# A change to a kernel

A Trainium2 kernel in raw Bass. Each change is traced through the code before it is run; then its result is given, and at the end why.

## The inputs

From the reference program:

~~~python
D_MODEL = 1024
BATCH = 1
SEQ = 128
DEPTH = 2
DEC_BATCH = 1
DEC_SEQ = 512
PAST_LEN = 128
GRID_W = 64
N_HEADS = 8
HEAD_DIM = 64
W_ATT = N_HEADS * HEAD_DIM
NA_ROWS = 8
NA_COLS = 16
NA_SPAN = 2 * NA_COLS
ROPE_BASE = 10000.0
Q_BLOCK = 128
W_CONV = 512
CONV_K = 31
W_POOL = 512
POOL_WINDOWS = (2, 4, 8, 16)
POOL_GROUP = W_POOL // len(POOL_WINDOWS)
W_SGU = 512
SGU_GROUPS = 4
SGU_GROUP_W = W_SGU // SGU_GROUPS
SGU_CHUNK = 128
N_BRANCH = 4
BRANCH_W = 512
N_EXPERTS = 16
EC_CAPACITY = 2
D_EXPERT = 1024
EPS = 1e-6
NEG_INF = -1e30
IN_SIZES = (W_ATT, W_ATT, W_ATT, 2 * W_CONV, W_POOL, W_SGU, W_SGU, N_BRANCH * D_MODEL)
D_IN = sum(IN_SIZES)
IN_SPLITS = tuple(int(s) for s in np.cumsum(IN_SIZES)[:-1])
kernel_name = "hybrid_diffusion_parallel_mixer_step"
_drawn_inputs = setup_inputs
def setup_inputs(seed: int = 0) -> dict:
    key = jax.random.key(seed)
    ks = iter(jax.random.split(key, 40))
    nrm = lambda shape, s: jax.random.normal(next(ks), shape, jnp.float32) * s
    D = D_MODEL
    return {
        'x_prompt': nrm((BATCH, SEQ, D), 1.0),
        'x_sample': nrm((DEC_BATCH, DEC_SEQ, D), 1.0),
        'cache_k': nrm((DEC_BATCH, DEPTH, N_HEADS, PAST_LEN, HEAD_DIM), 1.0),
        'cache_v': nrm((DEC_BATCH, DEPTH, N_HEADS, PAST_LEN, HEAD_DIM), 1.0),
        'c': nrm((DEC_BATCH, D), 1.0),
        'c_ctx': nrm((D,), 1.0),
        'w_ada': nrm((DEPTH, D, 6 * D), 0.5 * D ** -0.5),
        'b_ada': nrm((DEPTH, 6 * D), 0.02),
        'norm1_g': 1.0 + nrm((DEPTH, D), 0.02),
        'w_in': nrm((DEPTH, D, D_IN), D ** -0.5),
        'rpb': nrm((DEPTH, N_HEADS, 2 * NA_ROWS - 1, 2 * NA_COLS - 1), 0.1),
        'conv_w': nrm((DEPTH, CONV_K, W_CONV), CONV_K ** -0.5),
        'conv_b': nrm((DEPTH, W_CONV), 0.02),
        'conv_ln_g': 1.0 + nrm((DEPTH, W_CONV), 0.02),
        'conv_ln_b': nrm((DEPTH, W_CONV), 0.02),
        'pool_w': nrm((DEPTH, len(POOL_WINDOWS), POOL_GROUP, POOL_GROUP), POOL_GROUP ** -0.5),
        'pool_scale': 1.0 + nrm((DEPTH, W_POOL), 0.02),
        'sgu_ln_g': 1.0 + nrm((DEPTH, W_SGU), 0.02),
        'sgu_ln_b': nrm((DEPTH, W_SGU), 0.02),
        'sgu_w': nrm((DEPTH, SGU_GROUPS, SGU_CHUNK, SGU_CHUNK), SGU_CHUNK ** -0.5),
        'sgu_b': 1.0 + nrm((DEPTH, SGU_GROUPS, SGU_CHUNK), 0.02),
        'w_branch': nrm((DEPTH, N_BRANCH, BRANCH_W, D), BRANCH_W ** -0.5),
        'w_out': nrm((DEPTH, D, D), D ** -0.5),
        'norm2_g': 1.0 + nrm((DEPTH, D), 0.02),
        'w_router': nrm((DEPTH, D, N_EXPERTS), D ** -0.5),
        'w1': nrm((DEPTH, N_EXPERTS, D, D_EXPERT), D ** -0.5),
        'w3': nrm((DEPTH, N_EXPERTS, D, D_EXPERT), D ** -0.5),
        'w2': nrm((DEPTH, N_EXPERTS, D_EXPERT, D), D_EXPERT ** -0.5),
        'final_g': 1.0 + nrm((D,), 0.02),
    }
def setup_inputs(seed=0):
    import zlib
    import numpy as np
    out = dict(_drawn_inputs(seed))
    spreads = {}
    factors = {'cache_k': 3.915,
     'cache_v': 3.288,
     'norm1_g': 2.902,
     'rpb': 8.0,
     'conv_b': 7.116,
     'conv_ln_g': 8.0,
     'conv_ln_b': 21.395,
     'pool_scale': 8.0,
     'sgu_ln_g': 8.0,
     'sgu_ln_b': 8.0,
     'sgu_b': 8.0,
     'norm2_g': 6.863,
     'final_g': 7.448}
    for name, (base, spread) in spreads.items():
        noise = np.random.default_rng([zlib.crc32(name.encode()), seed]).standard_normal(out[name].shape)
        drawn = base * np.exp(spread * noise) if base else spread * noise
        out[name] = __import__('jax').numpy.asarray(drawn.astype(out[name].dtype))
    for name, factor in factors.items():
        out[name] = (out[name] * factor).astype(out[name].dtype)
    return out
~~~

## The kernel

This version passes the check below. Parts that the changes do not touch are left out, as marked.

~~~python
from contextlib import ExitStack
import numpy as np
import concourse.bass as bass
from concourse import mybir
F32 = mybir.dt.float32
U32 = mybir.dt.uint32
I32 = mybir.dt.int32
ALU = mybir.AluOpType
ACT = mybir.ActivationFunctionType
AX = mybir.AxisListType.X
P = 128
LAYERS = 2
D = 1024
KC = D // P
LAT, CTX = 512, 128
TOK = LAT + CTX
# ... lines 17 to 20 left out
GRID_W, ROWS, COLS = 64, LAT // 64, 16
BW = 512
BC = BW // P
# ... lines 24 to 30 left out
NE = 16
CAPL, CAPC = 2 * LAT // NE, 2 * CTX // NE
CAP = CAPL + CAPC
HELPED = 48
HALVES = 2 * NE
EPS = 1e-6
NEG = -1e30
SLOTS = 3
# ... lines 39 to 43 left out
WIDE = 48
# ... lines 45 to 55 left out
PAIRED = ("pool", "u", "q", "k", "val")
PROJ = 2 * len(PAIRED)
MIX_ORDER = []
GATE_PAIRS = KC // 2 * 4
HK = KC // 2
for _l in range(LAYERS):
    _order = [("ada", _n) for _n in range(ADA_EARLY[0])] if _l == 0 else []
    for _name in PHASES:
        _n = ada_phase(_l, _name)
        _order += [(_name, 0)] if (_l, _name) != (0, "conv0") else []
        _order += [("ada", _n)] if _n is not None else []
    _order.insert(ADA_EARLY[0] if _l == 0 else 0, ("sums", 0))
    _order += [("pair", _p) for _p in range(GATE_PAIRS)]
    MIX_ORDER.append(_order + [("out", 0), ("out", 1)])
NEXT_ADA = [("ada", _n) for _n in range(ADA_EARLY[1])]
EXP_BLOCKS = 6
FIRST_BLOCKS, LOOP_BLOCKS, LAST_BLOCKS = 4, 3 * (HALVES - 2), 2
SLOT_OF, FILL_OF, MIX_AT, EXP_AT, BLOCK_AT = [], [], [], [], [{}, {}]
# ... lines 74 to 81 stand in the diff
        return n % SLOTS
    return 2 if (l, n) == (0, 4) else {5: 2, 6: 0, 7: 2, 8: 0, 9: 2, 10: 0, 11: 2}.get(n, 0)
def take(slot, l=None, block=None):
    if block:
        BLOCK_AT[l][block] = len(SLOT_OF)
    FILL_OF.append(SLOT_OF.count(slot))
    SLOT_OF.append(slot)
for _l in range(LAYERS):
    MIX_AT.append(len(SLOT_OF))
    for _n, _b in enumerate(MIX_ORDER[_l]):
        if _b[0] in PHASE_SLOT:
            _slot = PHASE_SLOT[_b[0]]
        elif _b[0] == "ada":
            _slot = ada_slot(_l, _b[1])
        else:
            _slot = SUM_SLOT if _b[0] == "sums" or _b == ("out", 0) else PAIR_SLOTS[_l][0 if _b[0] == "out" else _b[1] % 2]
        take(_slot, _l, _b)
# ... lines 99 to 107 stand in the diff
    return k // 2 + 1 if (l, norm) == (0, 0) else 4 + 2 * l + norm
SQUARES = [("in", 0), ("conv", 0), ("mix", 0), ("in", 1), ("conv", 1), ("mix", 1), ("in", 2)]
SQ_AT, ADD_AT, NORM_AT = {}, {}, {}
_sq = _add = _norm = 0
for _key in SQUARES:
    SQ_AT[_key], ADD_AT[_key] = _sq, _add
    _later = _key[0] == "in" and _key[1]
    _sq += 0 if _later else BC if _key[0] == "conv" else KC
    _add += 0 if _later else 3 if _key[0] == "conv" else KC - 1
    if _key[0] != "conv":
        NORM_AT[_key] = _norm
        _norm += 1
PER_LAYER = dict(
    x_stored=16, x_back=16, params_in=16, cache_in=32, pads_zero=1,
    tile_done=13, conv_sig=8, conv_in=8, pool_in=8, u_ready=4, zv_ready=5, q_in=8, k_in=8, v_in=8,
    conv_summed=1, conv_mean=1, conv_centred=8, conv_var=1, conv_norm=6, conv_ready=4,
    pool_d=4, poolw_done=4, pool_ready=8, sgu_norm=5, sgu_mixed=4, sgu_ready=4, turned=8, roped=8,
    v_turned=5, v_tok=5, prob_pad=1, bias_built=24,
    s_done=20, s_ready=40, p_exp=40, p_norm=40, p_turned=40, pt_ready=40, o_done=20, o_ready=8,
    h_sum=4, h_third=1, sum_ready=104, gate_step=182, gate_copy=104, gate_sum=104, gate_sig=32, br_done=8, br_terms=12, br_sums=48, br_step=84, br_copy=48, br_sum=48, br_read=32, br_used=24, out_done=8, ctx_out_done=2, x_mixed=8, xc_mixed=2, ctx_squared=2, ctx_norm_sum=1, ctx_var=1, ctx_root=1, xc_norm=1, hc_act=4, hc_pool=4,
    logits=2, logit_rows=2, logit_turned=2, logit_sub=2, aff_exp=2, aff_ready=2, aff_turned=2, aff_copied=2,
    gates_laid=1,
    xs_first=3, xs_parked=15, xs_ready=15, a_done=32, b_done=32, b_used=32, sil_ready=32, act_ready=32,
    gates_wide=1, index_ready=9, y_done=32, y_copied=33, y_scaled=32, y_added=15, y_helped=1, x_ready=2, sq_act=5, sq_dve=3, sq_pool=1, sq_sum=1)
def _layout(parts):
    at, out = 0, {}
# ... lines 134 to 137 left out
PAR, NPAR = _layout([("b_ada", 48), ("g1", KC), ("g2", KC), ("conv_b", BC), ("conv_g", BC),
                     ("conv_beta", BC), ("pool_scale", BC), ("conv_w", BC * TAPS), ("router", KC * NE),
# ... lines 140 to 147 left out
def step_kernel(nc, a):
    with ExitStack() as ctx:
        def sb(name, n):
            return ctx.enter_context(nc.sbuf_tensor(name, [P, n], F32))
        def sem(name):
            return ctx.enter_context(nc.semaphore(name))
        ring = sb("ring", SLOTS * 4096)
        region_x = sb("region_x", KC * TOK)
        hT = sb("hT", KC * TOK)
        region_m = sb("region_m", KC * TOK)
        region_b = sb("region_b", 3 * BC * TOK + BC * 656)
        region_r = sb("region_r", 7168)
        params = sb("params", NPAR)
        consts = sb("consts", NCON)
        sq = sb("sq", 2 * 656)
        sig = sb("sig", 2 * TOK)
        rstd = sb("rstd", 656)
        mod = sb("mod", 96)
# ... lines 166 to 171 stand in the diff
        def con(name, n):
            return consts[:, CON[name]:CON[name] + n]
        x = region_m[:, :].rearrange("p (k t) -> p k t", k=KC)
        h = hT[:, :].rearrange("p (k t) -> p k t", k=KC)
        ones, ident, perm = con("ones", P), con("ident", P), con("perm", P)
        cosT, sinT = con("cos", LAT), con("sin", LAT)
        mod3 = mod[:, :].rearrange("p (c g) -> p c g", g=2)
        msc = mscale[:, :].rearrange("p (n k g) -> p n k g", n=2, g=2)
        sq2 = sq[:, :].rearrange("p (b t) -> p b t", b=2)
        sig2 = sig[:, :].rearrange("p (b t) -> p b t", b=2)
        br_att = region_b[:, 0:2560].rearrange("p (c t) -> p c t", c=BC)
        br_pool = region_b[:, 2560:5120].rearrange("p (c t) -> p c t", c=BC)
        br_sgu = region_b[:, 5120:7680].rearrange("p (c t) -> p c t", c=BC)
        br_conv = region_b[:, 7680:7680 + BC * 656].rearrange("p (c t) -> p c t", c=BC)
        YP = CPAD + LAT + CPAD + CTX + CPAD
        ypad = region_b[:, 0:BC * YP].rearrange("p (b t) -> p b t", b=BC)
        vT = br_att
        first_block = region_x[:, 1024:5120]
        ada_row = region_x[:, 0:1024].rearrange("p (b n) -> p b n", b=2)
        ada_row_next = region_x[:, 4096:5120].rearrange("p (b n) -> p b n", b=2)
        mod_next = sig[:, 0:96].rearrange("p (c g) -> p c g", g=2)
        ada_part = small[:, 80:112].rearrange("p (m g c) -> p m g c", m=4, g=4)
        zp = region_r[:, 0:4 * PLEN].rearrange("p (c t) -> p c t", c=BC)
        zp_flat = region_r[:, 0:4 * PLEN]
        psum_a = region_r[:, 4 * PLEN:5 * PLEN]
        psum_b = region_r[:, 5 * PLEN:6 * PLEN]
# ... lines 198 to 200 left out
        k_rot = region_r[:, 0:2048].rearrange("p (c t) -> p c t", c=PAIRS)
        val = region_r[:, 2048:4608].rearrange("p (t c) -> p t c", t=TT)
        ck = region_r[:, 4608:5120].rearrange("p (c t) -> p c t", c=PAIRS)
        cv = region_r[:, 5120:5632]
        bias_m = region_r[:, 5632:7168].rearrange("p (b v s) -> p b v s", b=2, v=3)
        bias_w = rstd[:, 0:ROWS * WIDE].rearrange("p (r s) -> p r s", r=ROWS)
# ... lines 207 to 210 left out
        h_sums = ring[:, SUM_SLOT * 4096:SUM_SLOT * 4096 + 3 * HK * HALF].rearrange("p (s k t) -> p s k t", s=3, k=HK)
# ... lines 212 to 216 left out
        br_terms = region_b[:, 2560:4480].rearrange("p (s k t) -> p s k t", s=3, k=BK)
        branch = [region_b[:, 4480:5120], params[:, PAR["sgu_g"] + TOK:PAR["sgu_g"] + 2 * TOK]]
# ... lines 219 to 228 left out
        proj_sums = [region_x[:, 1024 + b * 512:1024 + (b + 1) * 512].rearrange("p (k n) -> p k n", k=HK) for b in range(3)]
# ... lines 230 to 233 left out
        def proj_block(l, q):
            return BLOCK_AT[l][PAIRED[q // 2], 0]
        def proj_weights(l, q):
            at = SLOT_OF[proj_block(l, q)] * 4096
            return ring[:, at:at + 4096].rearrange("p (k n) -> p k n", k=KC)[:, :, q % 2 * 2 * P:(q % 2 + 1) * 2 * P]
        def pair_weights(l, p):
            at = PAIR_SLOTS[l][p % 2] * 4096
            return ring[:, at:at + 2048].rearrange("p (k n) -> p k n", k=KC), \
                ring[:, at + 2048:at + 3072].rearrange("p (k n) -> p k n", k=BC)
        gv = region_x[:, 2560:5120].rearrange("p (t c) -> p t c", t=TT)
        mixed = region_x[:, 1920:2560]
        ctx_sq = sig[:, 128:128 + KC * CTX].rearrange("p (k t) -> p k t", k=KC)
        nmax, rsum, rinv = small[:, 0:2], small[:, 2:4], small[:, 4:6]
        stats6 = small[:, 8:38].rearrange("p (t s) -> p t s", t=TT)
        stats2 = small[:, 38:48].rearrange("p (t s) -> p t s", t=TT)
# ... lines 249 to 260 stand in the diff
        GATE_BANKS = [(PS[1][:, 1, 0:6 * CAP], 0, 6), (PS[3][:, 0, 0:6 * CAP], 6, 6), (PS[3][:, 1, 0:4 * CAP], 12, 4)]
        gates_laid = sq[0:NE, 0:NE * CAP].rearrange("p (e c) -> p e c", e=NE)
        x_sq = region_x[:, :].rearrange("p (k t) -> p k t", k=KC)
        logit_flat = region_r[:, 1664:2304]
        affW = region_r[0:NE, 640:1280]
        best = region_r[0:NE, 1280:1280 + CAP]
        aff = rstd[:, 0:80].rearrange("p (t e) -> p t e", t=TT)
        best_raw = region_r[0:NE, 1536:1536 + CAP].bitcast(U32)
        index = region_r[0:NE, 1536:1536 + CAP].bitcast(I32)
        rt_max, rt_sum = small[:, 56:61], small[:, 61:66]
        slot_loaded = [sem(f"slot_loaded{i}") for i in range(len(slots))]
        slot_used = [sem(f"slot_used{i}") for i in range(len(slots))]
        x_in = [sem("x_in0"), sem("x_in1")]
        start_in, mod_in, consts_in, first_in = sem("start_in"), sem("mod_in"), sem("consts_in"), sem("first_in")
        cond_in, cond_ready = sem("cond_in"), sem("cond_ready")
        stored, kv_stored, bias_in = sem("stored"), sem("kv_stored"), sem("bias_in")
        out_ready = sem("out_ready")
        names = """x_stored x_back params_in cache_in dve_step pool_step
            squared square_used norm_sum var_ready root_ready xr_ready h_ready hc_ready ada_rows ada_row_in ada_turned ada_part_in ada_half mod_sum mod_ready
            tile_done conv_sig conv_in pool_in u_ready zv_ready q_in k_in v_in
            pads_zero conv_summed conv_mean conv_centred conv_var conv_norm conv_ready
            pool_d poolw_done pool_ready sgu_norm sgu_mixed sgu_ready turned roped
            v_turned v_tok prob_pad bias_built
            s_done s_ready p_exp p_norm p_turned pt_ready o_done o_ready
            h_sum h_third sum_ready gate_step gate_copy gate_sum gate_sig br_done br_terms br_sums br_step br_copy br_sum br_read br_used out_done ctx_out_done x_mixed xc_mixed ctx_squared ctx_norm_sum ctx_var ctx_root xc_norm hc_act hc_pool
            logits logit_rows logit_turned logit_sub aff_exp aff_ready aff_turned aff_copied
            gates_laid
            xs_first xs_parked xs_ready a_done b_done b_used sil_ready act_ready
            gates_wide index_ready y_done y_copied y_scaled y_added y_helped x_ready sq_act sq_dve sq_pool sq_sum""".split()
        S = {n: sem(n) for n in names}
        block = ctx.enter_context(nc.Block())
        def linker(eng, own):
            n = {}
            def inc(ins, name=own, by=1):
                n[name] = n.get(name, 0) + by
                ins.then_inc(S[name], by)
                return n[name]
            def link(ins, name=own):
                eng.wait_ge(S[name], inc(ins, name))
            return link, inc
        def needs(eng, l):
            def need(name, n):
                eng.wait_ge(S[name], l * PER_LAYER[name] + n)
            return need
        @block.sync
        def _(sp):
            def load(n, src):
                s = SLOT_OF[n]
                sp.wait_ge(slot_used[s], FILL_OF[n] + 1)
                sp.dma_start(slots[s][:, 0:src.shape[1]], src).then_inc(slot_loaded[s], 16)
            for half in range(2):
                at = slice(half * KC * TOK // 2, (half + 1) * KC * TOK // 2)
                sp.dma_start(region_m[:, at], a["x0"][:, at]).then_inc(x_in[half], 16)
            for slot in range(len(slots)):
                sp.sem_inc(slot_used[slot], 1)
            for l in range(LAYERS):
                need = needs(sp, l)
                def expert_block(n):
                    if n < FIRST_BLOCKS:
                        return a["w_first"][l, n]
                    n -= FIRST_BLOCKS
# ... lines 322 to 354 stand in the diff
            sp.wait_ge(stored, 16 * KC)
            sp.wait_ge(kv_stored, 2 * 16 * LAYERS)
        @block.tensor
        def _(pe):
            pending = []
            def mm(*args, **kw):
                ins = pe.matmul(*args, **kw)
                if pending:
                    ins.then_inc(slot_used[pending.pop(0)], 1)
                return ins
            def weights(n, turns=0):
                s = SLOT_OF[n]
                pe.wait_ge(slot_loaded[s], 16 * (FILL_OF[n] + 1 + turns))
                return slots[s].rearrange("p (k n) -> p k n", k=KC)
            def read(n):
                pending.append(SLOT_OF[n])
# ... lines 371 to 376 left out
            def norm_sum(key):
# ... lines 378 to 385 left out
                need = needs(pe, key[1] - 1)
                for step, (name, n, k) in enumerate((("sq_dve", 1, 5), ("sq_act", 3, 2), ("sq_pool", 1, 1), ("sq_sum", 1, 7))):
# ... lines 388 to 395 left out
            def layer(l):
                need = needs(pe, l)
                block_at = BLOCK_AT[l]
# ... lines 399 to 422 left out
                def ada_rows(l, n, ps):
                    w = weights(BLOCK_AT[l]["ada", n])
# ... lines 425 to 432 left out
                    read(BLOCK_AT[l]["ada", n])
# ... lines 434 to 480 left out
                if l:
                    read(block_at["conv0", 0])
# ... lines 483 to 490 left out
                read(block_at["conv1", 0])
# ... lines 492 to 546 left out
                for q, phase in ((0, "pool"), (2, "u")):
# ... lines 548 to 552 left out
                    read(block_at[phase, 0])
# ... lines 554 to 567 left out
                read(block_at["v", 0])
# ... lines 569 to 584 left out
                def turn(name, src, m, n):
# ... lines 586 to 588 left out
                    else:
                        need("conv_norm", 2)
# ... lines 591 to 622 left out
                read(block_at["q", 0])
# ... lines 624 to 631 left out
                read(block_at["k", 0])
# ... lines 633 to 639 left out
                read(block_at["val", 0])
                units = attention_units()
                pair_scores = PS[2][:, 0, :], PS[3][:, 1, :]
                def scores(u):
# ... lines 644 to 653 left out
                    if cb is None:
# ... lines 655 to 667 left out
                def turn_probs(u, hb):
# ... lines 669 to 671 left out
                    for i, (c0, _, _) in enumerate(key_chunks(units[u][1])):
                        last = pe.transpose(PS[2][:, 1, i * P:(i + 1) * P], prob[:, hb, c0:c0 + P], ident)
                    last.then_inc(S["p_turned"], 1)
                def weigh_values(u):
# ... lines 676 to 679 left out
                    if cb is None and m + 1 < PAIRS:
                        need("s_ready", 2 * u + 3)
                    chunks = key_chunks(cb)
                    for i, (_, n, src) in enumerate(chunks):
                        for hb in range(2):
                            rows, cols = slice(hb * HD, (hb + 1) * HD), slice((2 * m + hb) * HD, (2 * m + hb + 1) * HD)
                            out = PS[2][rows, 0, 384:512] if cb is None else PS[3][rows, 0, cb * P:(cb + 1) * P]
# ... lines 687 to 750 left out
                for p in range(GATE_PAIRS):
                    n, i, q = GATE_ORDER[p // 4], 2 * p, p + PROJ
                    weights(block_at["pair", p])
# ... lines 754 to 788 left out
                    if p == GATE_PAIRS - 1:
                        read(sums)
# ... lines 791 to 810 left out
                    if p < GATE_PAIRS - 2:
                        read(block_at["pair", p])
                read(block_at["pair", GATE_PAIRS - 2])
                read(block_at["pair", GATE_PAIRS - 1])
# ... lines 815 to 832 left out
                for m in range(KC):
# ... lines 834 to 840 left out
                    if m % 4 == 3:
                        last.then_inc(S["ctx_out_done"], 1)
                        read(block_at["out", m // 4])
# ... lines 844 to 852 left out
                def logits(where, chunks):
                    b, at = (0, slice(0, LAT)) if where == "lat" else (1, slice(LAT, TOK))
                    for k in chunks:
# ... lines 856 to 859 left out
                        router = PAR["router"] + k * NE
# ... lines 861 to 879 left out
                def turn_affinities(part):
                    need("aff_ready", part)
                    turn_tokens(part == 1, lambda t: aff[:, t, :], NE, "aff_turned")
# ... lines 883 to 895 left out
                a_ps, b_ps = PS[0][:, 0, 0:HC], PS[0][:, 1, 0:HC]
                y_ps = PS[1][:, 0, 0:HC]
                def spread_gates():
                    need("gates_laid", 1)
                    if l + 1 < LAYERS:
                        pe.wait_ge(S["ada_part_in"], ADA_BLOCKS * (l + 1) + ADA_EARLY[l + 1])
                    for ps, e, n in GATE_BANKS:
                        last = pe.matmul(ps, ones[0:NE, :], sq[0:NE, e * CAP:(e + n) * CAP], start=True, stop=True)
                    last.then_inc(S["gates_wide"], 1)
                def expert_block(n, turns, ps, moving, done):
                    w = weights(EXP_AT[l] + n, turns)
                    for m in range(4):
                        for k in range(KC):
                            for at in range(0, P, WCOLS):
                                z = (m, k, at) == (3, KC - 1, P - WCOLS)
                                ins = (pe.matmul if z else mm)(
                                    ps[at:at + WCOLS, m * CAP:(m + 1) * CAP],
                                    w[:, k, m * P + at:m * P + at + WCOLS], moving[:, k, :],
                                    start=k == 0, stop=k == KC - 1, tile_position=(0, at))
                    ins.then_inc(S[done], 1)
                    read(EXP_AT[l] + n)
                def up_blocks(i, n, turns, first):
                    if not first:
                        need("sil_ready", i)
                    expert_block(n, turns, a_ps, xs, "a_done")
                    if not first:
                        need("b_used", i)
                    expert_block(n + 1, turns, b_ps, xs, "b_done")
                def down_block(i, n, turns):
                    need("y_copied", i - 1)
                    need("act_ready", i - 1)
                    expert_block(n, turns, y_ps, act, "y_done")
                need("xs_first", 3)
                up_blocks(0, 0, 0, True)
                spread_gates()
                up_blocks(1, 2, 0, False)
                with pe.Fori(1, NE) as e:
                    need("xs_ready", e)
                    up_blocks(2 * e, FIRST_BLOCKS, e - 1, False)
                    down_block(2 * e, FIRST_BLOCKS + 2, e - 1)
                    up_blocks(2 * e + 1, FIRST_BLOCKS + 3, e - 1, False)
                    down_block(2 * e + 1, FIRST_BLOCKS + 5, e - 1)
                for b in range(LAST_BLOCKS):
                    need("y_copied", HALVES - 1 + b)
                    need("act_ready", HALVES)
                    expert_block(FIRST_BLOCKS + LOOP_BLOCKS + b, 0, y_ps, act, "y_done")
# ... lines 942 to 946 left out
        @block.scalar
        def _(sc):
# ... lines 949 to 961 left out
            def modulate(l, norm, chunks=range(KC)):
                at = KC * NORM_AT["mix" if norm else "in", l]
                for k in chunks:
                    sc.wait_ge(S["mod_ready"], mods(l, norm, k))
                    sc.wait_ge(S["xr_ready"], at + k + 1)
                    if k < ACT_CHUNKS:
                        sc.activation(h[:, k, LAT:TOK], h[:, k, LAT:TOK], ACT.Identity, scale=msc[:, norm, k, 1:2],
                                      bias=mod3[:, 24 * norm + k, 1:2])
                    sc.activation(h[:, k, 0:LAT], h[:, k, 0:LAT], ACT.Identity, scale=msc[:, norm, k, 0:1],
                                  bias=mod3[:, 24 * norm + k, 0:1]).then_inc(S["h_ready"], 1)
# ... lines 972 to 980 left out
            def layer(l):
                need = needs(sc, l)
# ... lines 983 to 1074 left out
                def conv_roots():
                    need("conv_norm", 2)
                    sc.activation(rstd[:, 0:CLEN], rstd[:, 0:CLEN], ACT.Sqrt).then_inc(S["root_ready"], 1)
                def conv_silu(c):
                    need("conv_norm", 2 + c + 1)
                    for t0, at, n in ((0, 0, LAT), (LAT, CCTX, CTX)):
                        last = sc.activation(br_conv[:, c, t0:t0 + n], br_conv[:, c, at:at + n], ACT.Silu,
                                             scale=par("conv_g", BC)[:, c:c + 1],
                                             bias=par("conv_beta", BC)[:, c:c + 1])
# ... lines 1084 to 1140 left out
                def exp_scores(u, hb):
                    need("s_ready", 2 * u + hb + 1)
                    lo = 320 if units[u][1] is None else 64
                    sc.activation(prob[:, hb, lo:448], prob[:, hb, lo:448], ACT.Exp,
                                  bias=nmax[:, hb:hb + 1], accum_out=rsum[:, hb:hb + 1]).then_inc(S["p_exp"], 1)
# ... lines 1146 to 1245 left out
                for k in range(KC):
                    sc.wait_ge(S["mod_ready"], mods(l, 1, k))
                    sc.wait_ge(S["xr_ready"], KC * NORM_AT["mix", l] + k + 1)
                    sc.activation(h[:, k, 0:LAT], h[:, k, 0:LAT], ACT.Identity, scale=msc[:, 1, k, 0:1],
                                  bias=mod3[:, 24 + k, 0:1]).then_inc(S["h_ready"], 1)
# ... lines 1251 to 1257 left out
                for k in range(4):
                    sc.activation(h[:, k, LAT:TOK], h[:, k, LAT:TOK], ACT.Identity, scale=msc[:, 1, k, 1:2],
                                  bias=mod3[:, 24 + k, 1:2]).then_inc(S["hc_act"], 1)
# ... lines 1261 to 1269 left out
                def silu(i):
                    need("a_done", i + 1)
                    if i >= 2:
                        need("act_ready", i // 2 * 2)
                    sc.activation(sil[i % 2], PS[0][:, 0, 0:HC], ACT.Silu).then_inc(S["sil_ready"], 1)
                def next_slots(e, c0, c1):
                    if e < NE:
                        return take_slots(nc, sc, mybir.EngineType.Activation, index, e, h, xs_next, c0, c1)
                next_slots(1, 0, CAP // 2)
                silu(0)
                next_slots(1, CAP // 2, CAP).then_inc(S["xs_parked"], 1)
                silu(1)
                for e in range(1, NE):
                    if e < NE - 1:
                        need("xs_ready", e)
                        next_slots(e + 1, 0, CAP // 2)
                    silu(2 * e)
                    if e < NE - 1:
                        next_slots(e + 1, CAP // 2, CAP).then_inc(S["xs_parked"], 1)
# ... lines 1289 to 1295 left out
        @block.vector
        def _(v):
# ... lines 1298 to 1330 left out
            def layer(l):
                need = needs(v, l)
# ... lines 1333 to 1420 left out
                for b, t0, t1 in ((0, 0, LAT), (1, CCTX, CLEN)):
                    link(v.tensor_scalar(rstd[:, t0:t1], PS[3][:, b, 0:t1 - t0], 1.0 / BW, EPS, ALU.mult, ALU.add),
                         "conv_norm")
# ... lines 1424 to 1428 left out
                for c in range(BC):
                    inc(v.tensor_tensor(br_conv[:, c, 0:CLEN], br_conv[:, c, 0:CLEN], rstd[:, 0:CLEN], ALU.mult),
                        "conv_norm")
# ... lines 1432 to 1463 left out
                def biased(u, hb):
# ... lines 1465 to 1469 left out
                    if cb is not None:
                        need("bias_built", 3 * (2 * m + hb + 1))
# ... lines 1472 to 1474 left out
                    lo = 320 if cb is None else 64
                    v.tensor_reduce(nmax[:, hb:hb + 1], pr[:, lo:448], AX, ALU.max, negate=True)\
                        .then_inc(S["s_ready"], 1)
                def normed(u, hb):
                    lo = 320 if units[u][1] is None else 64
# ... lines 1480 to 1517 left out
                def branch_sums(p):
                    at = BLOCK_AT[l]["pair", p]
                    v.wait_ge(slot_loaded[SLOT_OF[at]], 16 * (FILL_OF[at] + 1))
# ... lines 1521 to 1579 left out
                def mix_context(part):
                    need("ctx_out_done", part + 1)
# ... lines 1582 to 1601 left out
                def affinities_first(part):
# ... lines 1603 to 1605 left out
                    by_grp = PS[2][:, part - 1, 0:n * P].rearrange("p (t g s) -> p t s g", t=n, g=4)[:, :, 0:NE, :]
                    link(v.tensor_reduce(at, by_grp, AX, ALU.add))
                    link(v.tensor_reduce(rt_max[:, t0:t0 + n], at, AX, ALU.max))
                    link(v.tensor_tensor(at, at, rt_max[:, t0:t0 + n].unsqueeze(2).broadcast_to([P, n, NE]), ALU.subtract),
                         "logit_sub")
                def affinities_last(part):
# ... lines 1612 to 1616 left out
                    link(v.tensor_tensor(at, at, rt_sum[:, t0:t0 + n].unsqueeze(2).broadcast_to([P, n, NE]), ALU.mult),
# ... lines 1618 to 1626 left out
                link(v.tensor_copy(affW[:, 0:LAT], PS[2][0:NE, 0, :]), "aff_copied")
# ... lines 1628 to 1642 left out
                link(v.tensor_copy(affW[:, LAT:TOK], PS[2][0:NE, 1, 0:CTX]), "aff_copied")
                for c in range(CAPL, CAP, 8):
                    top(c, CAPL, LAT, TOK, CAPC)
                link(v.tensor_scalar(best_raw[:, CAPL:CAP], best_raw[:, CAPL:CAP], float(LAT), None, ALU.add), "index_ready")
                take_slots(nc, v, mybir.EngineType.DVE, index, 0, h, xs, CAPL + 5, CAPL + 11).then_inc(S["xs_first"], 1)
                v.tensor_tensor(gates_laid, best.unsqueeze(1).broadcast_to([NE, NE, CAP]),
                                ident[0:NE, 0:NE].unsqueeze(2).broadcast_to([NE, NE, CAP]), ALU.mult).then_inc(S["gates_laid"], 1)
                for g, (c0, c1) in enumerate(((0, CAPL), (CAPL, CAP))):
# ... lines 1651 to 1653 left out
                def copy_y(j):
                    e, half = divmod(j, 2)
                    rows = slice(4 * half, 4 * half + 4)
                    need("y_done", j + 1)
# ... lines 1658 to 1660 left out
                    gates = bank[:, (e - first) * CAP:(e - first + 1) * CAP]
                    v.tensor_tensor(y_gated[e % 2][:, rows, :], PS[1][:, 0, 0:HC].rearrange("p (k c) -> p k c", k=4),
# ... lines 1663 to 1666 left out
                    v.tensor_tensor(y_gated[e % 2][:, rows, :], y_gated[e % 2][:, rows, :], gates.unsqueeze(1).broadcast_to([P, 4, CAP]),
                                    ALU.mult).then_inc(S["y_scaled"], 1)
                v.sem_inc(S["y_copied"], 1)
                for i in range(HALVES):
                    e, half = divmod(i, 2)
                    need("b_done", i + 1)
                    need("sil_ready", i + 1)
                    if half == 0:
                        inc(v.tensor_tensor(sil[0], PS[0][:, 1, 0:HC], sil[0], ALU.mult), "b_used")
                    elif e < NE - 1:
# ... lines 1677 to 1680 left out
                    if half:
                        link(v.tensor_tensor(flat(act)[:, HC:2 * HC], PS[0][:, 1, 0:HC], sil[1], ALU.mult), "b_used")
                        v.tensor_copy(flat(act)[:, 0:HC], sil[0]).then_inc(S["act_ready"], 2)
                    if i == HALVES - 2 and l + 1 < LAYERS:
                        v.wait_ge(S["params_in"], 16 * (l + 2))
                        modulation(l + 1, 0, "g1", mod_next)
                need("y_scaled", HALVES - 2)
                need("y_added", NE - 2)
                add_slots(nc, v, mybir.EngineType.DVE, index, NE - 2, x, y_gated, HELPED, CAP).then_inc(S["y_helped"], 1)
                copy_y(HALVES - 2)
                copy_y(HALVES - 1)
                need("y_scaled", HALVES)
                need("y_added", NE - 1)
                need("y_helped", 1)
                add_slots(nc, v, mybir.EngineType.DVE, index, NE - 1, x, y_gated, CAP // 2, CAP).then_inc(S["x_ready"], 1)
# ... lines 1696 to 1712 left out
        @block.gpsimd
        def _(g):
# ... lines 1715 to 1731 left out
                    g.wait_ge(S["mod_ready"], mods(l, norm, k))
                    g.wait_ge(S["xr_ready"], at + k + 1)
                    g.tensor_scalar(h[:, k, LAT:TOK], h[:, k, LAT:TOK], msc[:, norm, k, 1:2],
                                    mod3[:, 24 * norm + k, 1:2], ALU.mult, ALU.add).then_inc(S["hc_ready"], 1)
            def layer(l):
                need = needs(g, l)
                if l:
                    g.wait_ge(S["x_ready"], l * PER_LAYER["x_ready"])
                link(g.memset(ypad, 0.0))
                g.memset(zp, 0.0).then_inc(S["pads_zero"], 1)
                for n in range(ADA_EARLY[0] if l == 0 else 0):
                    ada_sum(l, n, mod3)
                    modulate_context(0, 0, (2 * n, 2 * n + 1))
                if l:
                    modulate_context(l, 0)
                at_sums = BLOCK_AT[l]["sums", 0]
                left, right = slice(0, HALF), slice(HALF, TOK)
                g.wait_ge(slot_used[SUM_SLOT], FILL_OF[at_sums] + 1)
                g.wait_ge(S["h_ready"], KC * (NORM_AT["in", l] + 1))
                g.wait_ge(S["hc_ready"], (KC - ACT_CHUNKS) * (l + 1))
                link(g.tensor_tensor(h_sums[:, 0], h_low[:, :, right], h_low[:, :, left], ALU.subtract), "h_sum")
                link(g.tensor_tensor(h_sums[:, 1], h_high[:, :, right], h_sums[:, 0], ALU.subtract), "h_sum")
                link(g.tensor_tensor(h_sums[:, 2], h_sums[:, 1], h_high[:, :, left], ALU.subtract), "h_sum")
                need("x_stored", 16)
                link(g.tensor_tensor(early_third, h_high[:, :, right], h_low[:, :, right], ALU.subtract), "h_sum")
                g.sem_inc(slot_loaded[SUM_SLOT], 16)
                def weight_sums(q):
                    if q < PROJ:
                        at, w, (sum1, sum2, sum4) = proj_block(l, q), proj_weights(l, q), proj_sums
                    else:
                        at, w, (sum1, sum2, sum4) = BLOCK_AT[l]["pair", q - PROJ], pair_weights(l, q - PROJ)[0], w_sums[l]
                    g.wait_ge(slot_loaded[SLOT_OF[at]], 16 * (FILL_OF[at] + 1))
                    w11, w12 = w[:, 0:HK, 0:P], w[:, HK:KC, 0:P]
                    w21, w22 = w[:, 0:HK, P:2 * P], w[:, HK:KC, P:2 * P]
                    def free(step):
# ... lines 1767 to 1781 left out
                def pool_chunk(c):
# ... lines 1783 to 1794 left out
                    for e, (at, apart) in enumerate(((0, PCTX - PPAD), (LAT - 8, PCTX - PPAD - LAT + CTX))):
                        ends = region_r[:, base + at:base + at + 2 * apart].rearrange("p (b t) -> p b t", b=2)[:, :, 0:8]
# ... lines 1797 to 1832 left out
                    low, high = branch_in[n][:, 0:BK, :], branch_in[n][:, BK:BC, :]
                    def free(step):
                        if p > 4:
                            need("br_step", old - 7 + step)
                        else:
                            need("br_read", 8)
                    free(2)
                    link(g.tensor_tensor(br_terms[:, 0], low[:, :, right], low[:, :, left], ALU.subtract), "br_terms")
                    free(4)
                    link(g.tensor_tensor(br_terms[:, 1], high[:, :, right], br_terms[:, 0], ALU.subtract), "br_terms")
                    free(5)
                    link(g.tensor_tensor(br_terms[:, 2], br_terms[:, 1], high[:, :, left], ALU.subtract), "br_terms")
                    link(g.tensor_tensor(low[:, :, right], high[:, :, right], low[:, :, right], ALU.subtract), "br_terms")
                need("roped", 2 * PAIRS)
# ... lines 1847 to 1855 stand in the diff
                    for var in range(3):
                        at = WIDE // 3 - 8 * var
                        g.tensor_tensor(
                            bias_m[:, head % 2, var, :].rearrange("p (g r j) -> p g r j", g=4, r=ROWS),
                            bias_w[:, :, at:at + 32].rearrange("p r (g j) -> p g r j", g=4),
                            mask[:, var, :].rearrange("p (g j) -> p g j", g=4).unsqueeze(2).broadcast_to([P, 4, ROWS, 8]),
                            ALU.add).then_inc(S["bias_built"], 1)
                weight_sums(PROJ)
                build_bias(0)
                build_bias(1)
                for p in range(1, GATE_PAIRS):
                    weight_sums(PROJ + p)
                    if p >= 4 and p % 4 == 0:
                        branch_terms(p)
                    if p in (3, 6, 8):
                        head = 2 * (3, 6, 8).index(p) + 2
                        build_bias(head)
                        build_bias(head + 1)
# ... lines 1874 to 1884 left out
                take_slots(nc, g, mybir.EngineType.Pool, index, 0, h, xs, CAPL + 11, CAP).then_inc(S["xs_first"], 1)
                def add_rows(e):
# ... lines 1887 to 1889 left out
                    last = e == NE - 1
                    if last:
                        need("y_helped", 1)
                    slots_here = {NE - 1: CAP // 2, NE - 2: HELPED}.get(e, CAP)
                    ins = add_slots(nc, g, mybir.EngineType.Pool, index, e, x, y_gated, 0, slots_here)
                    ins.then_inc(S["x_ready" if last else "y_added"], 1)
                for e in range(NE):
# ... lines 1897 to 1905 left out
        _, at = nc.values_load_multi_w_load_instructions(
            index[e:e + 1, c:c + n], engines=(which,), min_val=0, max_val=TOK - 1,
            skip_runtime_bounds_check_because="top-k places are columns of a row of TOK")
# ... lines 1909 to 1912 left out
        last = eng.tensor_tensor(x[:, :, token], x[:, :, token], y_gated[e % 2][:, :, c:c + 1], ALU.add)
# ... lines 1914 to 1923 left out
def attention_units():
    return [(pair, cb) for pair in range(PAIRS) for cb in (0, 1, 2, 3, None)]
def key_chunks(cb):
    if cb is None:
# ... lines 1928 to 1933 left out
def _constants():
# ... lines 1935 to 1951 left out
    for var, cb in enumerate((0, 1, 3)):
# ... lines 1953 to 1976 left out
def kernel(**inputs):
    import concourse.bacc as bacc
# ... lines 1979 to 1985 left out
    w_ada = i["w_ada"]
    first_two = w_ada[:, :, 0:2 * D].reshape(L, D, 2, 4, D // 4).transpose(0, 1, 3, 2, 4).reshape(L, D, 2 * D)
    ada, into = _blocks(np.concatenate([first_two, w_ada[:, :, 2 * D:]], -1)), _blocks(np.concatenate(parts, -1))
    at = {name: n for n, name in enumerate(PHASES)}
# ... lines 1990 to 1997 left out
    w_mix = [np.stack([weight_block(l, *b) for b in MIX_ORDER[l] if b[0] not in ("sums", "pair")]) for l in range(L)]
    w_ada = np.stack([weight_block(1, *b) for b in NEXT_ADA])
# ... lines 2000 to 2002 left out
    w_exp = w_exp.reshape(L, HALVES + 2, 3, P, 4096)
    w_first, w_last = w_exp[:, 0:2, 0:2].reshape(L, FIRST_BLOCKS, P, 4096), w_exp[:, HALVES:, 2]
    w_exp = w_exp[:, 2:HALVES]
    params = np.zeros((L, P, NPAR), np.float32)
    row = lambda v: np.broadcast_to(v.reshape(L, 1, -1), (L, P, v[0].size))
    for name, value in (
# ... lines 2009 to 2012 left out
            ("router", i["w_router"].reshape(L, KC, P, NE).transpose(0, 2, 1, 3).reshape(L, P, -1)),
# ... lines 2014 to 2019 left out
    wide = np.zeros((L, HEADS, 15, 31 + 2 * 24), np.float32)
    wide[..., 24:55] = i["rpb"]
    q = np.arange(P)
    qrow, qcol = (q // 8) % 8, (q // 64) * 8 + q % 8
    at_row = np.arange(ROWS)[None, :] - qrow[:, None] + 7
    at_col = np.arange(WIDE)[None, :] - 16 - qcol[:, None] + 15 + 24
    bias = wide[:, :, at_row[:, :, None], at_col[:, None, :]]
    arrays = {
        "x0": tokens.T.reshape(KC, P, TOK).transpose(1, 0, 2).reshape(P, -1),
        "cond": np.concatenate([np.stack([i["c"][0], i["c_ctx"]], -1).reshape(KC, P, 2).transpose(1, 0, 2)
                                .reshape(P, -1), np.zeros((P, 30), np.float32)], 1),
        "consts": consts, "params": params, "bias": bias,
        "w_conv0": weight_block(0, "conv0", 0), "w_mix0": w_mix[0], "w_mix1": w_mix[1], "w_ada": w_ada, "w_pair": w_pair, "w_exp": w_exp, "w_first": w_first, "w_last": w_last,
        "ck": i["cache_k"][0].reshape(L, PAIRS, 2, P, HD).transpose(0, 2, 4, 1, 3).reshape(L, P, PAIRS, P),
# ... lines 2034 to 2040 stand in the diff
        a[name] = nc.dram_tensor(f"out_{name}", shape, F32, kind="ExternalOutput").ap()
    step_kernel(nc, a)
    r = run(nc, [{f"in_{k}": v for k, v in arrays.items()}], core_ids=[0]).results[0]
    y = r["out_y"].transpose(1, 0, 2).reshape(D, TOK).T
    new_k = r["out_new_k"].reshape(L, 2, HD, PAIRS, CTX).transpose(0, 3, 1, 4, 2).reshape(1, L, HEADS, CTX, HD)
    new_v = r["out_new_v"].reshape(L, CTX, HEADS, HD).transpose(0, 2, 1, 3)[None]
    return (np.ascontiguousarray(y[LAT:][None]), np.ascontiguousarray(y[:LAT][None]),
            np.ascontiguousarray(new_k), np.ascontiguousarray(new_v))
~~~

## The check

Each version is built for the chip and then run in the instruction-level simulator with its race detector on. The run must end, and the outputs must be finite and agree with the reference within bounds. A version can fail by a data race, a semaphore race, a deadlock, NaN or inf, wrong values, a read of memory that it has not written, or a refusal by the build. The simulator fills memory that was never written with NaN and refuses most reads of bytes that still belong to an earlier tile.

## Change 1, to the kernel above

~~~diff
--- before.py
+++ after.py
@@ -74,8 +74,9 @@
 PAIR_SLOTS = [(2, 0), (2, 0)]
 SUM_SLOT = 1
 ADA_SLOTS = (0, 1, 2, 0)
-EARLY_SLOT = 6
-EXP_SLOTS = [(3, 4, 5, 1, 2, 0), (3, 4, 0, 1, 5, 2)]
+FIRST_SLOTS = (7, 3, 6, 0)
+LOOP_SLOTS = (4, 1, 5, 2, 7, 3)
+AHEAD = 8
 PHASE_SLOT = dict(conv0=2, conv1=0, pool=2, u=0, v=2, q=0, k=2, val=0)
 def ada_slot(l, n):
     if n < ADA_EARLY[0]:
@@ -99,9 +100,8 @@
     for _n, _b in enumerate(NEXT_ADA if _l == 0 else []):
         take(ADA_SLOTS[_n], 1, _b)
     EXP_AT.append(len(SLOT_OF))
-    take(EARLY_SLOT)
-    for _n in range(EXP_BLOCKS * NE - 1):
-        take(EXP_SLOTS[_l][_n % EXP_BLOCKS])
+    for _n in range(EXP_BLOCKS * NE):
+        take(FIRST_SLOTS[_n] if _n < FIRST_BLOCKS else LOOP_SLOTS[(_n - FIRST_BLOCKS) % EXP_BLOCKS])
 def tile_count(phase, m):
     return m + 1 + {"conv0": 0, "conv1": 4, "v": 8}[phase]
 def mods(l, norm, k):
@@ -166,6 +166,7 @@
         mscale = sb("mscale", 2 * 2 * KC)
         cond = sb("cond", 2 * KC + 30)
         small = sb("small", 112)
+        spare = sb("spare", 4096)
         PS = [ctx.enter_context(nc.psum_tensor(f"ps{i}", [P, 2, 512], F32)) for i in range(4)]
         def par(name, n):
             return params[:, PAR[name]:PAR[name] + n]
@@ -249,12 +250,12 @@
         vroot = small[:, 48:53]
         merged = region_x[:, :].rearrange("p (k t) -> p k t", k=KC)
         slots = [ring[:, b * 4096:(b + 1) * 4096] for b in range(SLOTS)] + \
-            [region_b[:, 6144:10240], region_b[:, 2048:6144], region_x[:, 0:4096], region_r[:, 3072:7168]]
+            [region_b[:, 6144:10240], region_b[:, 2048:6144], region_x[:, 0:4096], region_r[:, 3072:7168], spare[:, :]]
         xs = region_r[:, 0:KC * CAP].rearrange("p (k c) -> p k c", k=KC)
         HC = 4 * CAP
-        sil = [region_r[:, 3200 + b * HC:3200 + (b + 1) * HC] for b in range(2)]
+        sil = [region_x[:, 4096 + b * HC:4096 + (b + 1) * HC] for b in range(2)]
         xs_next = region_b[:, 0:KC * CAP].rearrange("p (k c) -> p k c", k=KC)
-        act = region_r[:, 4608:4608 + KC * CAP].rearrange("p (f c) -> p f c", f=KC)
+        act = region_b[:, 640:640 + KC * CAP].rearrange("p (f c) -> p f c", f=KC)
         y_gated = [region_r[:, 1664:2304].rearrange("p (k c) -> p k c", k=KC),
                    region_r[:, 2560:3200].rearrange("p (k c) -> p k c", k=KC)]
         token_gates = region_b[:, 1280:1920].rearrange("p (k c) -> p k c", k=KC)
@@ -322,33 +323,52 @@
                     return a["w_exp"][l, n // 3, n % 3] if n < LOOP_BLOCKS else a["w_last"][l, n - LOOP_BLOCKS]
                 def load_expert(n):
                     load(EXP_AT[l] + n, expert_block(n))
+                def load_bias(head):
+                    if head:
+                        need("bias_built", 3 * head)
+                    else:
+                        need("conv_norm", 2 + BC)
+                    sp.dma_start(bias_w, a["bias"][l, head]).then_inc(bias_in, 16)
                 whole = 0
                 for n, (name, p) in enumerate(MIX_ORDER[l]):
                     if name == "sums":
                         continue
+                    if name == "pair" and p in (4, 7, 9):
+                        load_bias({4: 3, 7: 5, 9: 7}[p])
                     load(MIX_AT[l] + n, a["w_pair"][l, p] if name == "pair" else a[f"w_mix{l}"][whole])
                     whole += name != "pair"
+                    if name == "pair" and p in (0, 1, 3, 6, 8):
+                        load_bias({0: 0, 1: 1, 3: 2, 6: 4, 8: 6}[p])
+                    if (name, p) == ("pair", 11):
+                        load_expert(0)
                     if (name, p) == ("pair", 12):
                         need("o_ready", 2 * PAIRS)
                         sp.wait_ge(kv_stored, 2 * 16 * (l + 1))
-                        load_expert(0)
+                        load_expert(2)
                     if (name, p) == ("pair", 13):
                         need("br_step", 56)
                         load_expert(1)
                     if (l, n) == (0, 0):
                         sp.dma_start(first_block, a["w_conv0"]).then_inc(first_in, 16)
                 need("br_read", 32)
-                load_expert(2)
+                load_expert(4)
                 if l == 0:
                     for n, b in enumerate(NEXT_ADA[:SLOTS]):
                         load(BLOCK_AT[1][b], a["w_ada"][n])
-                for n in range(3, EXP_BLOCKS * NE):
-                    if SLOT_OF[EXP_AT[l] + n] == SLOTS + 2:
-                        need("ctx_out_done", 2)
+                else:
+                    load_expert(3)
+                    load_expert(5)
+                need("ctx_out_done", 2)
+                load_expert(6)
+                if l == 0:
+                    for at, b in enumerate(NEXT_ADA[SLOTS:], SLOTS):
+                        load(BLOCK_AT[1][b], a["w_ada"][at])
+                    load_expert(5)
+                load_expert(7)
+                if l == 0:
+                    load_expert(3)
+                for n in range(AHEAD, EXP_BLOCKS * NE):
                     load_expert(n)
-                    if (l, n) == (0, 3):
-                        for at, b in enumerate(NEXT_ADA[SLOTS:], SLOTS):
-                            load(BLOCK_AT[1][b], a["w_ada"][at])
             for k in range(KC):
                 sp.wait_ge(out_ready, k + 1)
                 sp.dma_start(a["y"][:, k, :], h[:, k, :]).then_inc(stored, 16)
@@ -1847,9 +1867,6 @@
                 g.memset(prob[:, :, 0:64], 0.0).then_inc(S["prob_pad"], 1)
                 mask = con("mask", 96).rearrange("p (v s) -> p v s", v=3)
                 def build_bias(head):
-                    if head:
-                        need("bias_built", 3 * head)
-                    g.dma_start(bias_w, a["bias"][l, head]).then_inc(bias_in, 16)
                     g.wait_ge(bias_in, l * (16 * HEADS) + 16 * (head + 1))
                     if head >= 2:
                         need("s_ready", 10 * (head // 2) - 3 + head % 2)
@@ -2034,7 +2051,8 @@
         "cv": i["cache_v"][0].transpose(0, 2, 1, 3).reshape(L, P, BW),
     }
     arrays = {k: np.ascontiguousarray(v) for k, v in arrays.items()}
-    nc = bacc.Bacc("TRN2", target_bir_lowering=False, num_devices=1)
+    nc = bacc.Bacc("TRN2", target_bir_lowering=False, num_devices=1,
+                   dynamic_dma_scratch_size=64)
     a = {k: nc.dram_tensor(f"in_{k}", v.shape, F32, kind="ExternalInput").ap() for k, v in arrays.items()}
     a["x_store"] = nc.dram_tensor("x_store", (P, KC * TOK), F32, kind="Internal").ap()
     for name, shape in (("y", (P, KC, TOK)), ("new_k", (L, P, PAIRS, CTX)), ("new_v", (L, CTX, BW))):
~~~

### Trace

1. The hunks in order:
 - (a) Constants: `EARLY_SLOT` and `EXP_SLOTS` go. `FIRST_SLOTS = (7, 3, 6, 0)`, `LOOP_SLOTS = (4, 1, 5, 2, 7, 3)` and `AHEAD = 8` come.
 - (b) `take` for the 96 expert blocks uses these, altering `SLOT_OF` and `FILL_OF`.
 - (c) New SBUF tensor `spare`, 4096 floats.
 - (d) `slots` gains index 7; `sil` moves to region_x 4096:4736, `act` to region_b 640:1280.
 - (e) SP: bias loads into `bias_w` (rstd 0:384), new order of expert loads.
 - (f) Pool: the bias wait and DMA go.
 - (g) `dynamic_dma_scratch_size=64`.

2. Counts for (a) and (b). `EXP_BLOCKS * NE` = 96 = 4 first + 90 loop + 2 last. Blocks 0 to 3 get slots 7, 3, 6, 0. Blocks 4 to 9 get 4, 1, 5, 2, 7, 3; blocks 10 to 15 the same. Blocks 94 and 95 get loop positions 0 and 1, slots 4 and 1. The six loop slots are distinct, so each gains one fill per trip and `16 * (FILL_OF[n] + 1 + turns)` names the right fill. The loaded side of the handshake is sound.

3. Space for (c) and (g). `spare` adds 16 KiB a partition. The Trainium skill's SBUF page puts the DMA-descriptor scratch at 16 KiB, which is what (g) shrinks. NPAR and NCON stand in left-out lines, so the total cannot be formed. Whether a remaining Pool DMA exists is also in left-out lines.

4. Bias loads, (e) and (f). Does SP overwrite rstd too early? Head 0 waits `need("conv_norm", 2 + BC)` = 6, the count after the two statistics and four multiplies reading rstd. Head h waits `bias_built` 3*h, reached only when all three adds of each previous head finished. Each DMA therefore follows the last one's consumption, and `bias_in` at 16*(head+1) is met by one set of increments only. Left-out readers of rstd between conv and attention cannot be judged.

5. Can SP's new waits block a pair load? Head 3 is loaded before pair 4 and waits `bias_built` 9, i.e. build_bias(2), which Pool runs after `weight_sums(PROJ + 3)`; pair 3 is loaded before that. Pool already ran build_bias(2) and (3) before `weight_sums(PROJ + 4)`. Heads 5 and 7 sit the same way at pairs 7 and 9. DVE's `branch_sums(4)` placing relative to `s_ready` 7 is left out. No cycle is visible here.

6. Expert load order on SP, layer 0: 0 (slot 7), 2 (slot 6), 1 (slot 3), 4 (slot 4), ada 0 to 2 (slots 0, 1, 2), 6 (slot 5), ada 3 (slot 0), 5 (slot 1), 7 (slot 2), 3 (slot 0), then 8 onward. Within each slot this follows `FILL_OF` order: slot 0 has ada 0, ada 3, expert 3. Block 6 in region_x 0:4096 follows `ctx_out_done` 2. In layer 1, blocks 3 and 5 follow pair 15 and out 0. These first fills can all proceed.

7. Release side. `read` does `pending.append(SLOT_OF[n])`, and `mm` attaches `ins.then_inc(slot_used[pending.pop(0)], 1)` to the next matmul. So a block's release rides on the first matmul of the following block. The final matmul of a block is a plain `pe.matmul`, so it never pops. `spread_gates` uses `pe.matmul` too, so block 1's release rides on block 2's first matmul.

8. The loop is `with pe.Fori(1, NE) as e:`. A Python `with` body runs once while building, so the slot popped at its first `mm` is fixed for all 15 trips. On entry `pending` holds block 3's slot, from `up_blocks(1, 2, 0, False)`. On leaving the body it holds block 9's slot, from `down_block(2 * e + 1, FIRST_BLOCKS + 5, e - 1)`. Do these agree, as the single recorded instruction demands?
 - Before, layer 0: block 3 had `EXP_SLOTS[0][2]` = 5, and block 9, position 8 % 6 = 2, had 5. Layer 1: 0 and 0. Equal in both layers.
 - After: block 3 has `FIRST_SLOTS[3]` = 0; block 9 has `LOOP_SLOTS[5]` = 3. Unequal.

9. Following `slot_used[3]` in layer 0. SP's initial `sem_inc` gives 1. Block 1 (fill 0) waits for 1. Its release gives 2. Block 9 (fill 1) waits for 2 and loads. Trip e = 1 runs blocks 4 to 9; its first matmul raises `slot_used[0]`, correct for block 3. The other five incs of the body release blocks 4 to 8 of the trip: slots 4, 1, 5, 2, 7. Trip e = 2 begins with the same recorded instruction and raises `slot_used[0]` again, where slot 3 was due.

10. SP reaches block 15: slot 3, `FILL_OF` = 2, `sp.wait_ge(slot_used[3], 3)`. The value is 2. The only remaining release of slot 3 is the leftover in `pending`, popped by the first matmul after the loop. PE in trip 2 gets through blocks 10 to 14, loaded before 15, then waits in `weights` for `slot_loaded[3]` at 16 * (1 + 1 + 1) = 48, which stays at 32. SP waits on PE and PE on SP. No other printed engine raises `slot_used[3]`.

11. Remaining place: `sil` in region_x 4096:4736 overlaps `ada_row_next` (4096:5120). ACT writes `sil[0]` after `a_done` 1, while of the printed lines only `spread_gates`, after `up_blocks(0)`, waits on `ada_part_in`. The readers of that row and any ACT wait are left out, so a race is possible but not shown. `act` at region_b 640:1280 lies between `xs_next` (ends 640) and `token_gates` (starts 1280), and below slot 4 at 2048: disjoint.

12. Weighing. The mismatch of steps 8 to 10 uses only printed lines and holds on every schedule, in layer 0's second loop trip. The `sil` overlap and the space question rest on unseen lines. The extra increments of `slot_used[0]` would matter only in layer 1, which is not reached. The expected first failure is a hang, with SP and PE waiting over slot 3.

Verdict before the run: it deadlocks (chance of passing: 8 in 100).

### Result

The version deadlocked.

~~~text
DeadlockException: Deadlock detected!
simulate(): machine quiescent with 43 timeline(s) still parked — deadlock:
  core 0 I-10538: parked on SemWait { wait: SyncWait { sync_type: semaphore, id: 223, ant_name: Some("a_done"), wait_mode: sem_ge_imm, wait_value: Some(7), wait_reg: None }, receive_overhead_ns: 4 }
  core 0 I-197: parked on SemWait { wait: SyncWait { sync_type: semaphore, id: 111, ant_name: Some("slot_used3"), wait_mode: sem_ge_imm, wait_value: Some(3), wait_reg: None }, receive_overhead_ns: 0 }
  core 0 I-28991: parked on SemWait { wait: SyncWait { sync_type: semaphore, id: 230, ant_name: Some("y_done"), wait_mode: sem_ge_imm, wait_value: Some(4), wait_reg: None }, receive_overhead_ns: 7 }
  core 0 I-34369: parked on SemWait { wait: SyncWait { sync_type: semaphore, id: 232, ant_name: Some("y_scaled"), wait_mode: sem_ge_imm, wait_value: Some(4), wait_reg: None }, receive_overhead_ns: 8 }
  core 0 I-3918: parked on SemWait { wait: SyncWait { sync_type: semaphore, id: 103, ant_name: Some("slot_loaded3"), wait_mode: sem_ge_reg, wait_value: None, wait_reg: Some("PE_tmp_3848") }, receive_overhead_ns: 29 }
[cut]
~~~

## Trying a fix

Steps 8 to 10 found this. SP is parked on slot_used3 >= 3 for block 15; PE wants slot_loaded3, and y_done 4 is block 15's product. The slot carried into the loop, FIRST_SLOTS[3] = 0, must equal the one carried round, LOOP_SLOTS[5] = 3.

~~~diff
--- before.py
+++ after.py
@@ -76,5 +76,5 @@
 ADA_SLOTS = (0, 1, 2, 0)
 FIRST_SLOTS = (7, 3, 6, 0)
-LOOP_SLOTS = (4, 1, 5, 2, 7, 3)
+LOOP_SLOTS = (4, 1, 5, 2, 7, 0)
 AHEAD = 8
 PHASE_SLOT = dict(conv0=2, conv1=0, pool=2, u=0, v=2, q=0, k=2, val=0)
~~~

The body's first matmul now releases slot 0 for block 3 and for every ninth-position block. The six loop slots stay distinct; blocks 0 to 7 keep their slots, and block 9 waits only for block 3, released by block 4. Slot 3 serves block 1 alone. Layer 1's slot 0 fills follow through FILL_OF. The remaining risk is a race the hang hid. The readers of ada_row_next, which sil overlaps, are left out but likely finish before a_done 1. Chance of passing: 80 in 100.

The patched version passed the check.

The run confirms that slot 0 pending both on entry to the loop and at the end of its body cures the hang, in the simulator, not on a chip. "every ninth-position block" is false: slot 0 goes to the sixth block of each six, from block 9. "block 9 waits only for block 3" holds for its slot; SP first issues block 8. The `ada_row_next` order was guessed at left-out lines. Given up: slot 3's reuse in the loop, and a loop that leaves slot 0 unused.

## Why change 1 failed

An increment recorded on an instruction of the loop body names one semaphore for all trips, so the slot pending on entry has to be the slot pending at the end of the body. The rule comes from the code: `mm` pops `pending` while the body is built, once. In the earlier passing kernel these lines were protected because blocks 3 and 9 shared a slot, 5 in layer 0 and 0 in layer 1. A chip would hang too; the Trainium skill's page on debugging hangs lists unsatisfiable semaphore waits as a cause.

The trace in hindsight. Step 8 decided it, by comparing the slot pending at loop entry with the one at loop exit; steps 9 and 10 gave the counts, and they hold. Step 3 left the sum of space open; the run shows that the build accepted the version. Steps 4 and 5 rested partly on left-out rstd readers and DVE order; the run got past layer 0's bias loads. Step 6 assumed four early ada blocks, whose count is not printed. The `sil` overlap of step 11 remains in the patched version, which met no race in the simulator; the lines that order it are left out.

To carry over. When slots are reassigned around a hardware loop whose releases are queued across blocks, compare the slot pending on entry with the slot pending at the end of the body: the recorded increment names one semaphore for all trips.
